# A change to a kernel

A Trainium2 kernel in Tile. Each change is traced through the code before it is run; then its result is given, and at the end why.

## The inputs

From the reference program:

~~~python
D_MODEL = 1024
BATCH = 1
SEQ = 1024
DEPTH = 1
N_MEM = 256
MAX_POS_OFFSET = 1024
BLOCK = 128
RMS_EPS = 1e-6
NEG_INF = -1e30
MLA_HEADS = 8
MLA_NOPE = 64
MLA_ROPE = 32
MLA_V = 64
MLA_QK_DIM = MLA_NOPE + MLA_ROPE
MLA_Q_RANK = 384
MLA_KV_RANK = 256
ROPE_THETA = 10000.0
MLA_WIDTH = MLA_HEADS * MLA_V
DIL_PAIRS = ((128, 1), (512, 4), (2048, 16))
DIL_GROUPS = 3
DIL_HEADS_PER_GROUP = 4
DIL_HEADS = DIL_GROUPS * DIL_HEADS_PER_GROUP
DIL_HEAD_DIM = 128
DIL_WIDTH = DIL_HEADS_PER_GROUP * DIL_HEAD_DIM
MEM_HEADS = 4
MEM_HEAD_DIM = 128
MEM_WIDTH = MEM_HEADS * MEM_HEAD_DIM
N_BRANCH = 3
D_FF = 2816
CONV_WIDTH = 3
OFF_Q = MLA_Q_RANK
OFF_KV = OFF_Q + MLA_KV_RANK
OFF_KR = OFF_KV + MLA_ROPE
OFF_DIL = OFF_KR + 3 * DIL_HEADS * DIL_HEAD_DIM
OFF_MEMQ = OFF_DIL + MEM_WIDTH
D_IN = OFF_MEMQ + N_BRANCH * D_MODEL
kernel_name = "hybrid_mla_dilated_memory_convffn"
_drawn_inputs = setup_inputs
def setup_inputs(seed: int = 0) -> dict:
    key = jax.random.key(seed)
    ks = jax.random.split(key, 24)
    f32 = jnp.float32
    def dense(k, fan_in, fan_out):
        return jax.random.normal(k, (DEPTH, fan_in, fan_out), f32) * fan_in ** -0.5
    def gain(k, n):
        return 1.0 + 0.05 * jax.random.normal(k, (DEPTH, n), f32)
    x = jax.random.normal(ks[0], (BATCH, SEQ, D_MODEL), f32)
    mem = jax.random.normal(ks[1], (BATCH, N_MEM, D_MODEL), f32)
    offset = jax.random.randint(ks[2], (BATCH, 1), 0, MAX_POS_OFFSET, dtype=jnp.int32)
    positions = (offset + jnp.arange(SEQ, dtype=jnp.int32)[None, :]).astype(jnp.int32)
    return {
        "x": x,
        "mem": mem,
        "positions": positions,
        "g_pre_mix": gain(ks[3], D_MODEL),
        "w_in": dense(ks[4], D_MODEL, D_IN),
        "b_gate": 0.1 * jax.random.normal(ks[5], (DEPTH, N_BRANCH * D_MODEL), f32),
        "mla_q_norm": gain(ks[6], MLA_Q_RANK),
        "w_uq": dense(ks[7], MLA_Q_RANK, MLA_HEADS * MLA_QK_DIM),
        "mla_kv_norm": gain(ks[8], MLA_KV_RANK),
        "w_ukv": dense(ks[9], MLA_KV_RANK, MLA_HEADS * (MLA_NOPE + MLA_V)),
        "g_mem": gain(ks[10], D_MODEL),
        "w_mem_kv": dense(ks[11], D_MODEL, 2 * MEM_WIDTH),
        "w_br_mla": dense(ks[12], MLA_WIDTH, D_MODEL),
        "w_br_dil": dense(ks[13], DIL_WIDTH, D_MODEL),
        "w_br_mem": dense(ks[14], MEM_WIDTH, D_MODEL),
        "w_o": dense(ks[15], D_MODEL, D_MODEL),
        "g_post_mix": gain(ks[16], D_MODEL),
        "g_pre_ffn": gain(ks[17], D_MODEL),
        "w_ffn_up": dense(ks[18], D_MODEL, 2 * D_FF),
        "conv_w": jax.random.normal(ks[19], (DEPTH, CONV_WIDTH, 2 * D_FF), f32) * CONV_WIDTH ** -0.5,
        "conv_b": 0.01 * jax.random.normal(ks[20], (DEPTH, 2 * D_FF), f32),
        "w_ffn_down": dense(ks[21], D_FF, D_MODEL),
        "g_post_ffn": gain(ks[22], D_MODEL),
    }
def setup_inputs(seed=0):
    import zlib
    import numpy as np
    out = dict(_drawn_inputs(seed))
    spreads = {}
    factors = {'mla_q_norm': 4.069, 'mla_kv_norm': 3.044, 'g_mem': 3.251, 'conv_b': 6.87}
    for name, (base, spread) in spreads.items():
        noise = np.random.default_rng([zlib.crc32(name.encode()), seed]).standard_normal(out[name].shape)
        drawn = base * np.exp(spread * noise) if base else spread * noise
        out[name] = __import__('jax').numpy.asarray(drawn.astype(out[name].dtype))
    for name, factor in factors.items():
        out[name] = (out[name] * factor).astype(out[name].dtype)
    return out
~~~

## The kernel

This version passes the check below. Parts that the changes do not touch are left out, as marked.

~~~python
import math
from contextlib import ExitStack, contextmanager
import numpy as np
import concourse.bass as bass
import concourse.tile as tile
from concourse import mybir
from concourse._compat import with_exitstack
F32 = mybir.dt.float32
F32R = mybir.dt.float32r
BF16 = mybir.dt.bfloat16
I32 = mybir.dt.int32
AF = mybir.ActivationFunctionType
OP = mybir.AluOpType
AX = mybir.AxisListType
PSUM = bass.MemoryType.PSUM
DRAM = bass.MemoryType.DRAM
P = 128
S = 1024
D = 1024
NB = S // P
KD = D // P
NMEM = 256
EPS = 1e-6
MASKED = -1e30
QR, KVR, ROPE = 384, 256, 32
MLA_H, NOPE, MLA_V = 8, 64, 64
QK = NOPE + ROPE
OFF_DIL = QR + KVR + ROPE
DIL_HG, DH = 4, 128
DILS = (1, 4, 16)
PERM = (1, 4, 8)
SPAN = 128
OFF_MEMQ = OFF_DIL + 3 * 3 * DIL_HG * DH
OFF_GATE = OFF_MEMQ + 512
D_FF = 2816
NF = D_FF // P
MAGIC = 1.5 * 2.0 ** 23
def _two_pi_pieces():
    out, left = [], 2.0 * math.pi
    for _ in range(3):
        m, e = math.frexp(left)
        piece = math.floor(m * 4096.0) / 4096.0 * 2.0 ** e
        out.append(piece)
        left -= piece
    return out
C_ID, C_E, C_ROPE, C_ONE, C_MASK, C_TAB, C_TAB2 = 0, 128, 256, 260, 264, 392, 904
C_N = 1032
def _constants():
# ... lines 49 to 68 left out
    c[:, C_ROPE] = np.tile(np.float32(10000.0) ** (-np.arange(16, dtype=np.float32) / np.float32(16)), 8)
    c[:, C_ONE] = 1.0
    return c
NPG, NWR, NWH, NP, NPT, NRP, NO4 = 13, 4, 4, 3, 4, 5, 8
BRANCHES = ((2, "w_br_mem"), (0, "w_br_mla"), (1, "w_br_dil"))
DIRECT = 3
GATES = [(n, c) for n in (2, 0, 1) for c in range(0, 8, 2)]
class Kern:
    def __init__(self, tc, ctx, ins, out):
        self.tc, self.nc, self.out = tc, tc.nc, out
        self.i = ins
        self.sb = ctx.enter_context(tc.tile_pool(name="sb", bufs=1))
        self.where = {}
        self.dr = ctx.enter_context(tc.tile_pool(name="dr", bufs=1, space=DRAM))
        self.n = 0
    def name(self, s):
        self.n += 1
        return f"{s}_{self.n}"
    def t(self, tag, bufs, shape, dt=F32):
        return self.where.get(tag, self.sb).tile(shape, dt, tag=tag, bufs=bufs, name=self.name(tag))
    def pg(self, shape=(P, 1024), dt=F32):
        return self.t("pg", NPG, list(shape), dt)
    def pp(self, shape=(P, 1024), dt=F32):
        return self.t("p", NP, list(shape), dt)
    def pt(self, shape=(P, 1024), dt=F32R):
        return self.t("pt", NPT, list(shape), dt)
    def arena(self, dt=F32R, shape=(P, 2, 1024), tag="ht"):
        return self.t(tag, {"ht": self.n_ht, "hx": 2, "hT": 5, "hU": 1, "hV": 2}[tag], list(shape), dt)
    def small(self, w=1, h=P):
        return self.t("sm", 24, [P, 16])[:h, :w]
    def junk(self):
        return self.t("y", 2, [P, 1024], BF16)
    def yst(self, shape=(P, 512)):
        return self.t("y", 2, list(shape))
    def ps(self, tag, shape=(P, 512)):
        if tag not in self.banks:
            tag = "f"
        bufs = self.banks[tag]
        return self.psum.tile(list(shape), F32, tag=tag, bufs=bufs, name=self.name(tag))
    def hi(self, out, src, scale=1.0):
        self.nc.scalar.activation(out, src, AF.Copy, scale=float(scale))
    def lo(self, out, src, hi, scale=1.0, eng=None):
        h = hi.bitcast(F32)
        if scale == 1.0:
            (eng or self.nc.vector).tensor_tensor(out, src, h, op=OP.subtract)
        else:
            self.nc.vector.scalar_tensor_tensor(out, src, float(scale), h, op0=OP.mult, op1=OP.subtract)
    def split(self, hi, lo, src, scale=1.0, eng=None):
        self.hi(hi, src, scale)
        self.lo(lo, src, hi, scale, eng)
    def mm3(self, out, l, r, start, stop):
        mm = self.nc.tensor.matmul
        mm(out, l[0], r[0], start=start, stop=False)
        mm(out, l[0], r[1], start=False, stop=False)
        mm(out, l[1], r[0], start=False, stop=stop)
    def load(self, dst, src, q=None):
        self.last_load = (q or self.nc.sync).dma_start(dst, src)
        return self.last_load
    def w_cols(self, w, c0, n=256, k=KD, eng=None, page=False):
        kp = 1024 // n
        his, los = [], []
        for k0 in range(0, k, kp):
            kk = min(kp, k - k0)
            raw = self.pg((P, kk, n)) if page else self.t("wr", NWR, [P, kk, n])
            self.load(raw, w[k0 * P:(k0 + kk) * P, c0:c0 + n].rearrange("(k p) c -> p k c", p=P))
            h = self.t("wh", NWH, [P, kk, n], F32R)
            l = self.t("wl", NWH, [P, kk, n], F32R)
            self.split(h, l, raw, eng=eng if k0 else None)
            his.append(h)
            los.append(l)
        def get(kk, m0, m):
            return tuple(t[kk // kp][:, kk % kp, m0:m0 + m] for t in (his, los))
        return get
# ... lines 142 to 155 left out
    def bcast(self, vec, n=1024):
        return bass.AP(tensor=vec.tensor, offset=vec.offset, ap=[[0, P], [1, n]])
    def norm_rows(self, out, x, g, eng=None):
        nc = self.nc
        ss = self.small()
        nc.scalar.activation(self.junk(), x, AF.Square, accum_out=ss)
        r = self.rstd(ss, 1, D)
        if eng is None:
            nc.vector.scalar_tensor_tensor(out, x, r, g, op0=OP.mult, op1=OP.mult)
        else:
            nc.scalar.activation(out, x, AF.Copy, scale=r)
            eng.tensor_tensor(out, out, g, op=OP.mult)
    def transposed(self, xn, dsts):
        nc = self.nc
        for q in range(2):
            tp = self.ps("t", (P, 4, P))
            for c in range(4):
                nc.tensor.transpose(tp[:, c, :], xn[:, (4 * q + c) * P:(4 * q + c + 1) * P], self.ident)
            for c0, n, hi, lo in dsts:
                if 4 * q <= c0 < 4 * q + 4:
                    self.split(hi, lo, tp[:, c0 - 4 * q:c0 - 4 * q + n, :])
    def consts(self):
        nc = self.nc
        c = self.sb.tile([P, C_N], F32, tag="cst", bufs=1, name="cst")
        one = self.small()
        nc.vector.memset(one, 1.0)
        nc.scalar.activation(one, one, AF.Sqrt)
        self.load(c[:, :P], self.i["const"][:, :P], nc.gpsimd)
        self.cst = c
        self.ident = c[:, C_ID:C_ID + P]
        self.mask = c[:, C_MASK:C_MASK + P]
    def params(self):
# ... lines 188 to 190 left out
        par = self.sb.tile([P, 208], F32, tag="par", bufs=1, name="par")
# ... lines 192 to 210 left out
    def rope_table(self):
        nc = self.nc
        e = nc.vector
        w = self.pg((P, 8, P))
        a, b, n1, c = (w[:, j, :] for j in range(4))
        col = lambda k: self.cst[:, C_ROPE + k:C_ROPE + k + 1]
        pos = self.pg((P, P), I32)
        src = self.i["positions"]
        self.load(pos, bass.AP(tensor=src.tensor, offset=src.offset, ap=[[P, NB], [0, 16], [1, P]]))
# ... lines 220 to 237 left out
        self.tD = self.dr.tile([2, 16, S], F32, name="tD")
        for j in range(2):
            nc.sync.dma_start(self.tD[j].rearrange("f (b t) -> b f t", b=NB), sc[:, j, :])
    def rope_rows(self, j, c0, n, reps):
        t = self.tD[j]
        return bass.AP(tensor=t.tensor, offset=t.offset + c0, ap=[[0, reps], [S, 16], [1, n]])
    def feature_unit(self, w, m0, rhs, k=KD, m=P):
        for half in range(2):
            u = self.ps("u")
            for kk in range(k):
                self.mm3(u[:m], w(kk, m0, m), [r(kk, half) for r in rhs], kk == 0, kk == k - 1)
            yield half, u
    def new_h(self):
        self.hQ = {(x, y): [self.arena(shape=(P, 4, 512), tag="hx" if (x, y) == (0, 1) else "ht") for _ in range(2)]
                   for x in range(2) for y in range(2)}
        self.hT = [lambda k, half, hl=hl: self.hQ[k // 4, half][hl][:, k % 4, :] for hl in range(2)]
    def startup(self):
        nc, i = self.nc, self.i
        gm, gp = self.pg(), self.pg()
        mT = [[self.pt((P, 4, NMEM)) for _ in range(2)] for _ in range(2)]
        xs = [self.pp(), self.pp()]
        ss = self.small(2)
        for b in range(2):
# ... lines 261 to 273 left out
        def loads(b0):
            for b in (b0, b0 + 1):
                xl.append(self.pp() if b in (2, 4) else self.pg())
                self.load(xl[-1], i["x"][b * P:(b + 1) * P, :])
        def norms(b0):
            ss = self.small(2)
            for a in range(2):
                nc.scalar.activation(self.junk(), xl[b0 + a], AF.Square, accum_out=ss[:, a:a + 1])
            r = self.rstd(ss, 2, D)
            for a in range(2):
                x = xl[b0 + a]
                if a:
                    nc.scalar.activation(x, x, AF.Copy, scale=r[:, a:a + 1])
                    nc.gpsimd.tensor_tensor(x, x, gp, op=OP.mult)
                else:
                    nc.vector.scalar_tensor_tensor(x, x, r[:, a:a + 1], gp, op0=OP.mult, op1=OP.mult)
        def blocks(b0):
            for q in range(4):
                tp = self.ps("t", (P, 2, 2 * P))
                for k in range(2):
                    for a in range(2):
                        nc.tensor.transpose(tp[:, k, a * P:(a + 1) * P], xl[b0 + a][:, (2 * q + k) * P:(2 * q + k + 1) * P],
                                            self.ident)
                sl = slice(b0 % 4 * P, (b0 % 4 + 2) * P)
                k = slice(2 * (q % 2), 2 * (q % 2) + 2)
                self.split(*[t[:, k, sl] for t in self.hQ[q // 2, b0 // 4]], tp)
        self.mk = [self.pg((P, 4, NMEM), F32R) for _ in range(2)]
        self.mv = [self.pg((P, 2, 512), F32R) for _ in range(2)]
        ws = [self.w_cols(i["w_mem_kv"], 0)]
        loads(0)
        for c in range(4):
            w = ws.pop()
            if c < 3:
                ws.append(self.w_cols(i["w_mem_kv"], 256 * (c + 1), eng=nc.gpsimd))
                loads(2 * c + 2)
            norms(2 * c)
            if c < 2:
                for j in range(2):
                    u = self.ps("u")
                    for k in range(KD):
                        self.mm3(u[:, :NMEM], w(k, j * P, P), [mem(0, k, 0, NMEM), mem(1, k, 0, NMEM)], k == 0, k == KD - 1)
                    h = 2 * c + j
                    self.split(self.mk[0][:, h, :], self.mk[1][:, h, :], u[:, :NMEM])
            else:
                for kt in range(2):
# ... lines 319 to 324 left out
    def spill_h(self):
        self.hD = self.dr.tile([4, P, 4, 512], F32, name="hD")
        for x in range(2):
            for hl in range(2):
                self.nc.gpsimd.dma_start(self.hD[2 * x + hl], self.hQ[x, 0][hl].bitcast(F32))
    def spill_T(self):
        self.tTD = self.dr.tile([8, P, 4, 512], F32, name="tTD")
        B = {q: [[t[:, 2 * j:2 * j + 2, :] for j in range(2)] for t in self.hQ[q]] for q in self.hQ}
        T = self.winograd_rhs(B, lambda n: [[self.pg((P, 2, 512), F32R) for _ in range(2)] for _ in range(2)], True, True)
    def reload_h(self, ahead, pairs):
        T = {n: [None] * 2 for n in range(1, 5)}
        for n in (1, 2, 4, 3):
            for hl in range(2):
                T[n][hl] = self.arena(shape=(P, 4, 512), tag="hV" if n == 1 else "hU" if (n, hl) == (3, 1) else "hT")
        for x in range(2):
            self.hQ[x, 0] = [self.arena(shape=(P, 4, 512)) for _ in range(2)]
        def sums(n, hl):
            return self.load(T[n][hl].bitcast(F32), self.tTD[2 * (n - 1) + hl])
        def quarters(x):
            for hl in range(2):
                for j in range(2):
                    i = self.load(self.hQ[x, 0][hl][:, 2 * j:2 * j + 2].bitcast(F32),
                                  self.hD[2 * x + hl][:, 2 * j:2 * j + 2])
            return i
        for n, hl in ((1, 0), (1, 1), (2, 0), (4, 0), (4, 1), (2, 1)):
            i = sums(n, hl)
        with self.tc.issue_after(i.ins):
            sums(3, 0)
            i = quarters(0)
        with self.tc.issue_after(i.ins):
            raw = [ahead(two) for two in pairs]
        with self.tc.issue_after(self.last_load.ins):
            sums(3, 1)
            quarters(1)
        of = lambda t: [lambda k, hl=hl: t[hl][:, k, :] for hl in range(2)]
        self.B = {"B11": of(self.hQ[0, 0]), "B21": of(self.hQ[1, 0]), "B22": of(self.hQ[1, 1]),
                  **{f"T{n}": of(T[n]) for n in T}}
        return raw
    def pair_scores(self, q, k):
        s = self.ps("s", (P, 2, 256))
        for a in range(2):
            self.mm3(s[:, a, :], [q[0][a], q[1][a]], [k[0][a], k[1][a]], True, True)
        return s
    def mem_branch(self):
        nc, i = self.nc, self.i
        self.yD = self.dr.tile([3, 4, P, S], F32, name="yD")
        ws = [self.w_cols(i["w_in"], OFF_MEMQ + 256 * c) for c in range(2)]
        for c, w in enumerate(ws):
            if c == 1:
                self.spill_T()
            for j in range(2):
                h = 2 * c + j
                q = [self.pg(dt=F32R) for _ in range(2)]
                for half, u in self.feature_unit(w, j * P, self.hT):
                    sl = slice(512 * half, 512 * half + 512)
                    self.split(q[0][:, sl], q[1][:, sl], u, DH ** -0.5)
                for pr in range(4):
                    qs = [[q[hl][:, (2 * pr + a) * P:(2 * pr + a + 1) * P] for a in range(2)] for hl in range(2)]
                    ks = [[self.mk[hl][:, h, :]] * 2 for hl in range(2)]
                    s = self.pair_scores(qs, ks)
                    nm, den, ri = self.small(2), self.small(2), self.small(2)
                    nc.vector.tensor_reduce(nm, s, axis=AX.X, op=OP.max, negate=True)
                    p = self.pp((P, 2, 256))
                    for a in range(2):
                        nc.scalar.activation(p[:, a, :], s[:, a, :], AF.Exp, bias=nm[:, a:a + 1], accum_out=den[:, a:a + 1])
# ... lines 390 to 393 left out
                    for kt in range(2):
                        for a in range(2):
                            nc.tensor.transpose(tp[:, kt, a, :], p[:, a, kt * P:(kt + 1) * P], self.ident)
                    pT = [self.pt((P, 2, 2 * P)) for _ in range(2)]
                    tv = tp.rearrange("p k a q -> p k (a q)")
                    self.split(pT[0], pT[1], tv)
                    if pr % 2 == 0:
                        o = self.ps("o")
                    for kt in range(2):
                        self.mm3(o[:, 256 * (pr % 2):256 * (pr % 2) + 256],
                                 [self.mv[hl][:, kt, h * P:(h + 1) * P] for hl in range(2)],
                                 [pT[hl][:, kt, :] for hl in range(2)], kt == 0, kt == 1)
                    if pr % 2 == 1:
                        y = self.yst()
                        nc.scalar.copy(y, o)
                        nc.gpsimd.dma_start(self.yD[1, h][:, 512 * (pr // 2):512 * (pr // 2) + 512], y)
    def latents(self):
        nc, i = self.nc, self.i
        craw = [None] * 5
        self.cT = [[None] * 5 for _ in range(2)]
        def unit(j, w, m0, st):
            craw[j] = self.pg()
            for half, u in self.feature_unit(w, m0, self.hT):
                sl = slice(512 * half, 512 * half + 512)
                nc.scalar.copy(craw[j][:, sl], u)
                if j in (0, 3):
                    nc.scalar.activation(st[:, sl], u, AF.Square)
                else:
                    sq = self.yst()
                    nc.scalar.activation(sq, u, AF.Square)
                    nc.vector.tensor_tensor(st[:, sl], st[:, sl], sq, op=OP.add)
        def norm(js, st, dim):
            ss, so = self.small(8), self.ps("o")
            for b in range(NB):
                nc.tensor.matmul(so[:, b:b + 1], st[:, b * P:(b + 1) * P], self.cst[:, C_ONE:C_ONE + 1],
                                 start=b == 0, stop=True, skip_group_check=True)
            nc.vector.tensor_copy(ss, so[:, 0:8])
            rs = self.rstd(ss, 8, dim)
            for j in js:
                for hl in range(2):
                    self.cT[hl][j] = self.pg(dt=F32R)
            for half in range(2):
                bc = self.ps("t")
# ... lines 437 to 440 left out
                for j in js:
                    nc.vector.scalar_tensor_tensor(craw[j][:, sl], craw[j][:, sl], self.g_c[:, j:j + 1], bc,
                                                   op0=OP.mult, op1=OP.mult)
                    self.split(self.cT[0][j][:, sl], self.cT[1][j][:, sl], craw[j][:, sl])
        st = self.pp()
        w = self.w_cols(i["w_in"], 0)
        unit(0, w, 0, st)
        unit(1, w, P, st)
        w = self.w_cols(i["w_in"], 256, n=P)
        unit(2, w, 0, st)
        norm((0, 1, 2), st, QR)
        st = self.pp()
        w = self.w_cols(i["w_in"], QR)
        unit(3, w, 0, st)
        unit(4, w, P, st)
        raw = self.t("wr", NWR, [P, 8, ROPE])
        self.load(raw, i["w_in"][:, QR + KVR:OFF_DIL].rearrange("(k p) c -> p k c", p=P))
        wkr = self.t("wh", NWH, [P, 8, P], F32R)
        for d0 in (0, 64):
            self.split(wkr[:, :, d0:d0 + 32], wkr[:, :, d0 + 32:d0 + 64], raw)
        T = self.t("wr", NWR, [P, 1024])
        for j in range(2):
            self.load(T[64 * j:64 * j + 64], self.rope_rows(j, 0, S, 4))
        self.kpe = [self.pg(dt=F32R) for _ in range(2)]
        r = slice(64, 128)
        for half in range(2):
            sl = slice(512 * half, 512 * half + 512)
            u = self.ps("u")
            for k in range(KD):
                for hl in range(2):
                    nc.tensor.matmul(u, wkr[:, k, :], self.hT[hl](k, half), start=k == hl == 0,
                                     stop=k == KD - 1 and hl == 1)
            tmp = self.yst()
            nc.vector.tensor_tensor(tmp, u, T[:, sl], op=OP.mult)
            kp = self.ps("u")
            nc.tensor.matmul(kp, self.cst[:, C_E:C_E + P], tmp, start=True, stop=True)
            self.split(self.kpe[0][r, sl], self.kpe[1][r, sl], kp[r])
        self.cq = [lambda k, half, hl=hl: self.cT[hl][k][:, 512 * half:512 * half + 512] for hl in range(2)]
        self.ckv = [lambda k, half, hl=hl: self.cT[hl][3 + k][:, 512 * half:512 * half + 512] for hl in range(2)]
        self.mla_wq()
        norm((3, 4), st, KVR)
    def mla_wq(self):
        i = self.i
        self.wqs = []
        for k in range(3):
            raw = self.t("wr", NWR, [P, 8, QK])
            self.load(raw, i["w_uq"][k * P:(k + 1) * P, :].rearrange("p (h c) -> p h c", c=QK))
            w = [self.t(t, NWH, [P, 8, P], F32R) for t in ("wh", "wl")]
            self.split(w[0][:, :, :QK], w[1][:, :, :QK], raw)
            self.split(w[0][:, :, QK:], w[1][:, :, QK:], raw[:, :, NOPE:])
            self.wqs.append(w)
        self.qT = self.pg()
        self.nc.gpsimd.memset(self.qT[:NOPE], 1.0)
        for j in range(2):
            self.load(self.qT[64 + 32 * j:96 + 32 * j], self.rope_rows(j, 0, S, 2))
    def mla_start(self):
        nc, i = self.nc, self.i
        self.oD = self.dr.tile([2, MLA_H * MLA_V, S], F32, name="oD")
        self.den = self.t("den", 1, [P, MLA_H, NB])
        self.kA, self.qA, self.vA = [[self.arena(tag=t) for _ in range(2)] for t in ("hx", "ht", "ht")]
        for a in range(2):
            for hl in range(2):
                self.load(self.kA[a][64:128, hl, :].bitcast(F32), self.kpe[hl].bitcast(F32)[64:128, :])
        nc.scalar.activation(self.small(), self.ident[:, :1], AF.Exp)
        self.wkv = self.mla_wkv(0)
# ... lines 506 to 509 left out
    def mla(self):
        for h in range(MLA_H):
            for m in range(4):
                p = self.mla_scores(h, m)
                self.mla_pair(h, m, p)
                if m == 1:
                    if h == 2:
                        self.wkv = self.mla_wkv(1)
                    if 0 < h < MLA_H - 1:
                        self.mla_q(h + 1)
            if h + 1 < MLA_H and h % 2 == 1:
                self.mla_k(h + 1)
            if h == 3:
                self.mla_v(1)
        self.nc.vector.reciprocal(self.den, self.den)
    def mla_wkv(self, hf):
        i = self.i
        raw = self.t("wr", NWR, [P, 2, 512])
        self.load(raw, i["w_ukv"][:, 512 * hf:512 * hf + 512].rearrange("(k p) c -> p k c", p=P))
        wkv = [self.t("wh", NWH, [P, 2, 2, 256], F32R), self.t("wl", NWH, [P, 2, 2, 256], F32R)]
        for k in range(2):
            ov = [w[:, k].rearrange("p t (h d) -> p h t d", d=64) for w in wkv]
            self.split(ov[0], ov[1], raw[:, k, :].rearrange("p (h t d) -> p h t d", t=2, d=64))
        return wkv
    def mla_v(self, hf):
        wkv = self.wkv
        pages = [self.vA[j // 2][:, j % 2, :] for j in range(4)]
        if hf == 1:
            pages[:2] = [self.pg(dt=F32R) for _ in range(2)]
        v = [p.rearrange("p (b h c) -> p b h c", b=2, c=P) for p in pages]
        n = 2
        for b2 in range(8 // n):
            u = self.ps("u", (P, n, 256))
            for a in range(n):
                b = n * b2 + a
                for k in range(2):
                    self.mm3(u[:, a, :], [self.cT[hl][3 + k][:, b * P:(b + 1) * P] for hl in range(2)],
                             [wkv[hl][:, k, 1, :] for hl in range(2)], k == 0, k == 1)
            for a in range(0, n, 2):
                d = v[(n * b2 + a) // 2]
                self.split(d[:, :, :, :64], d[:, :, :, 64:], u[:, a:a + 2, :].rearrange("p b (h c) -> p b h c", c=64))
        self.v = v
    def mla_k(self, h):
        m1 = 64 * (h % 4)
        wk = lambda k, m0, m: tuple(self.wkv[hl][:, k, 0, m1:m1 + m] for hl in range(2))
        for half, u in self.feature_unit(wk, 0, self.ckv, k=2):
            sl = slice(512 * half, 512 * half + 512)
            for a in range(2):
                self.split(self.kA[a][0:64, 0, sl], self.kA[a][0:64, 1, sl], u[64 * a:64 * a + 64])
    def mla_q(self, h):
        q = self.qA[h % 2]
        w = lambda k, m0, m: tuple(self.wqs[k][hl][:, h, :] for hl in range(2))
        for half, u in self.feature_unit(w, 0, self.cq, k=3):
            sl = slice(512 * half, 512 * half + 512)
            y = self.yst()
            self.nc.vector.tensor_tensor(y, u, self.qT[:, sl], op=OP.mult)
            self.split(q[:, 0, sl], q[:, 1, sl], y)
    def mla_scores(self, h, m):
# ... lines 568 to 571 left out
        for a in range(2):
            b = 2 * m + a
            L = P * (b + 1)
# ... lines 575 to 585 left out
            nc.vector.tensor_reduce(nm, sv, axis=AX.XY, op=OP.max, negate=True)
            p = self.pp() if a == 0 else self.t("wr", NWR, [P, 1024])
            nc.scalar.activation(p[:, :L].rearrange("p (c w) -> p c w", c=nch), sv, AF.Exp, bias=nm,
                                 accum_out=self.den[:, h, b:b + 1])
            ptile.append(p)
        return ptile
    def mla_pair(self, h, m, ptile):
# ... lines 593 to 595 left out
        for j2 in range(nk // 2):
# ... lines 597 to 602 left out
            if last:
                e = self.pt((P, 2, 3, P))
                self.split(e[:, 0], e[:, 1], tp[:, :3, :])
                rhs += [e[:, :, 0:2, :], e[:, :, 2, :]]
            else:
                e = self.pt((P, 2, 2, 2, P))
                tv = tp.rearrange("p (j a) q -> p j a q", j=2)
                self.split(e[:, :, 0], e[:, :, 1], tv)
                rhs += [e[:, 0], e[:, 1]]
        o = self.ps("o", (P, 2, 2, P))
        for j in range(nk):
            nc.tensor.matmul(o if j < nk - 1 else o[:, :, 1, :], self.v[j // 2][:, j % 2, h % 4, :], rhs[j],
                             start=j == 0, stop=j == nk - 1, skip_group_check=True)
        y = self.t("yo", 3, [P, 2, P])
        nc.scalar.copy(y, o[:, 0])
        nc.vector.tensor_tensor(y, y, o[:, 1], op=OP.add)
        nc.gpsimd.dma_start(self.oD[:, 64 * h:64 * h + 64, 256 * m:256 * m + 256], y.rearrange("p a q -> p (a q)"))
    def perm(self, ap, g):
        if g == 0:
            return ap
        return ap.rearrange("p (r l) -> p l r", r=PERM[g])
    def dilated(self):
        self.dD = self.dr.tile([3, 4, P, S], F32, name="dD")
        self.aD = self.dr.tile([3, 4, S], F32, name="aD")
        self.st = [self.t(f"st{g}", 1, [P, 8, 8]) for g in range(3)]
        heads = [(g, 2 * hp + j) for hp in range(2) for g in range(3) for j in range(2)]
        todo = [(part, g, h) for g, h in heads for part in range(3)]
        pairs = [todo[j:j + 2] for j in range(0, len(todo), 2)]
        ahead = lambda two: self.in_weights([OFF_DIL + ((part * 3 + g) * DIL_HG + h) * DH for part, g, h in two])
        raw = self.reload_h(ahead, pairs[:2])
        done = []
        for i, (g, h) in enumerate(heads):
            while len(done) < 3 * i + 3:
                n = len(done) // 2
                pages = [self.t("rp", NRP, [P, 1024]) for _ in range(2)]
                if n == len(raw):
                    raw.append(ahead(pairs[n]))
                self.winograd(raw[n], self.B, self.t("S", 1, [P, 2, 4, P]), self.t("tt", 1, [P, 2, 512]), *pages,
                              [PERM[g1] for _, g1, _ in pairs[n]])
                done += pages
            if i == len(heads) - 1:
                self.gates_start()
            self.dil_head(g, h, *done[3 * i:3 * i + 3])
    def in_weights(self, cols):
        raw = []
        for kh in range(2):
            r = self.t("wr", NWR, [P, 4, 2, P])
            for j, c in enumerate(cols):
                self.load(r[:, :, j, :], self.i["w_in"][kh * 512:(kh + 1) * 512, c:c + P].rearrange("(k p) c -> p k c", p=P))
            raw.append(r)
        return raw
    def dil_head(self, g, h, q, k, v):
# ... lines 655 to 658 left out
        W = P if g == 2 else 256
# ... lines 660 to 730 left out
    def dil_stats(self):
        nc = self.nc
        sD = self.dr.tile([3, S, 8], F32, name="sD")
        self.sn = []
        for g in range(3):
            nc.sync.dma_start(sD[g].rearrange("(t i) c -> i t c", i=P), self.st[g])
            d = self.t(f"sn{g}", 1, [P, 8, 8])
            r = PERM[g]
            for j in range(r):
                src = sD[g].rearrange("(j b l) c -> j l b c", j=r, b=8)[j]
                nc.sync.dma_start(d[j:P:r] if r > 1 else d, src)
            self.sn.append(d)
# ... lines 743 to 746 left out
        tt = nc.vector.tensor_tensor
        tt(z, m[0], m[1], op=OP.min)
        tt(z, z, m[2], op=OP.min)
# ... lines 750 to 753 left out
        tt(z, m[0], dn[0], op=OP.mult)
# ... lines 755 to 764 left out
    def dil_rows(self, sa):
        nc = self.nc
        for g in range(3):
            r = PERM[g]
            tp = self.ps("t")
            nc.tensor.transpose(tp[:32, :P], sa[g].rearrange("p h b -> p (h b)"), self.ident)
            y = self.yst()
            nc.scalar.copy(y[:32, :P].rearrange("p (j l) -> p j l", j=r), tp[:32, :P].rearrange("p (l j) -> p j l", j=r))
            for h in range(4):
                nc.scalar.dma_start(self.aD[g, h].rearrange("(j b l) -> b j l", j=r, b=NB),
                                    y[8 * h:8 * h + 8, :P].rearrange("b (j l) -> b j l", j=r))
    def dil_load(self, g, h):
        a, o = [self.t("o4", NO4, [P, 1024]) for _ in range(2)]
        self.load(a, bass.AP(tensor=self.aD.tensor, offset=self.aD[g, h].offset, ap=[[0, P], [1, S]]))
        self.load(o, self.dD[g, h])
        return a, o
    def dil_out(self, g, h, a, o):
        nc = self.nc
        nc.vector.tensor_tensor(a, o, a, op=OP.mult)
        if g == 0:
            self.tot = a
        else:
            tot = self.tot.rearrange("p (l r) -> p l r", r=PERM[g])
            nc.gpsimd.tensor_tensor(tot, tot, self.perm(a, g), op=OP.add)
        if g == 2:
            nc.gpsimd.dma_start(self.yD[0, h], self.tot)
# ... lines 791 to 808 left out
    def gate_weights(self, p):
        n, c = GATES[p]
        return self.in_weights([OFF_GATE + n * D + P * (c + j) for j in range(2)])
    def gate_pair(self, p, raw, us):
        nc = self.nc
        n, c = GATES[p]
        marks = self.winograd(raw, self.B, self.t("S", 1, [P, 2, 4, P]), self.t("tt", 1, [P, 2, 512]), *us)
        for j, u in enumerate(us):
            f = n * 8 + c + j
            nc.scalar.activation(u, u, AF.Sigmoid, bias=self.b_gate[:, f:f + 1])
            nc.scalar.dma_start(self.gD[n, c + j], u)
        return marks
    def gates_start(self):
        self.gD = self.dr.tile([3, KD, P, S], F32, name="gD")
        self.gate_pair(0, self.gate_weights(0), [self.t("rp", NRP, [P, 1024]) for _ in range(2)])
    def all_gates(self):
        tc = self.tc
        units = [(g, h) for h in range(4) for g in range(3)]
        ao, sa = {}, None
        self.dil_stats()
        raw = self.gate_weights(1)
        for p in range(1, len(GATES)):
            us = [self.t("gp", 3, [P, 1024]) for _ in range(2)]
            mid, last, end = self.gate_pair(p, raw, us)
            raw = self.gate_weights(p + 1) if p + 1 < len(GATES) else None
            if p == 1:
                with tc.issue_after(last):
                    sa = self.dil_weights()
            if p == 2:
                with tc.issue_after(end):
                    self.dil_rows(sa)
            for x, mark in enumerate((mid, last)):
                u = 2 * (p - 4) + x
                if 0 <= u < 12:
                    with tc.issue_after(mark):
                        self.dil_out(*units[u], *ao.pop(u))
            for u in (2 * (p - 2), 2 * (p - 2) + 1):
                if 0 <= u < 12:
                    ao[u] = self.dil_load(*units[u])
            if p in (1, 2, 9, 10):
                self.mla_out(p - 1 if p < 3 else p - 7)
    def merge(self):
        nc, i = self.nc, self.i
        acc = [None] * KD
        steps = [(n, c) for n in range(3) for c in range(KD)]
        wb = {}
        for x, (n, c) in enumerate(steps):
            br, name = BRANCHES[n]
            if c % 2 == 0:
                wb[0] = self.w_cols(i[name], P * c, k=4)
            if c == 0:
                yT = [[], []]
                if n == 0:
                    acc[0] = self.pg()
                for k in range(4):
                    src = self.pg() if n == 0 else self.t("wr", NWR, [P, 1024])
                    self.load(src, self.yD[(2, 0, 1)[br], k])
                    if n == 2:
                        h, l = self.pg(dt=F32R), self.pt()
                    else:
                        h = self.arena()
                        h, l = h[:, 0, :], h[:, 1, :]
                    self.split(h, l, src)
                    yT[0].append(h)
                    yT[1].append(l)
            gt = self.pp()
            self.load(gt, self.gD[br, c])
            if n == 0 and c > 0:
                acc[c] = self.pg()
            for half, u in self.feature_unit(wb[0], (c % 2) * P, [lambda k, half, hl=hl: yT[hl][k][:, 512 * half:512 * half + 512]
                                                                for hl in range(2)], k=4):
                sl = slice(512 * half, 512 * half + 512)
                if n == 0:
                    nc.vector.tensor_tensor(acc[c][:, sl], gt[:, sl], u, op=OP.mult)
                else:
                    nc.vector.tensor_tensor(gt[:, sl], gt[:, sl], u, op=OP.mult)
                    eng = nc.gpsimd if n == 1 else nc.vector
                    eng.tensor_tensor(acc[c][:, sl], acc[c][:, sl], gt[:, sl], op=OP.add)
        self.mrg = [[[None] * 4 for _ in range(2)] for _ in range(2)]
        for c in range(KD):
            for half in range(2):
                m = [self.mrg[hl][half] for hl in range(2)]
                if c % 2 == 0:
                    for hl in range(2):
                        m[hl][c // 2] = (self.pg((P, 2, 512), F32R) if half == 0 else
                                         self.t(("wh", "wl")[hl], NWH, [P, 2, 512], F32R))
                self.split(m[0][c // 2][:, c % 2, :], m[1][c // 2][:, c % 2, :], acc[c][:, 512 * half:512 * half + 512])
    def out_proj(self):
# ... lines 897 to 907 left out
        self.xD = self.dr.tile([S, D], F32, name="xD")
        self.h2 = [[[None] * 4 for _ in range(2)] for _ in range(2)]
        def products(b):
            half, bb = b // 4, b % 4
            u = [self.ps("u") for _ in range(2)]
            for h in range(2):
                for k in range(KD):
                    self.mm3(u[h], [self.mrg[hl][half][k // 2][:, k % 2, bb * P:(bb + 1) * P] for hl in range(2)],
                             [wo[hl][k // 2][:, k % 2, 512 * h:512 * h + 512] for hl in range(2)], k == 0, k == KD - 1)
            return u
# ... lines 918 to 939 left out
        def turn(b, hn):
            half, bb = b // 4, b % 4
            sl = slice(bb * P, (bb + 1) * P)
            self.transposed(hn, [(2 * cp, 2, self.h2[0][half][cp][:, :, sl], self.h2[1][half][cp][:, :, sl])
                                 for cp in range(4)])
# ... lines 945 to 951 left out
    def winograd_rhs(self, B, new, paged=False, spill=False):
        nc = self.nc
        T = {n: new(n) for n in (1, 3, 2, 4)}
        v, g = nc.vector.tensor_tensor, nc.gpsimd.tensor_tensor
        for j in range(2):
            def whole(t, x, y, tt):
                tt(t, B[x, y][0][j].bitcast(F32), B[x, y][1][j].bitcast(F32), op=OP.add)
            def parts(n, t):
                self.split(T[n][0][j], T[n][1][j], t)
                if spill:
                    for hl in range(2):
                        nc.gpsimd.dma_start(self.tTD[2 * (n - 1) + hl][:, 2 * j:2 * j + 2, :], T[n][hl][j].bitcast(F32))
# ... lines 964 to 981 left out
    def up_weights(self, f):
        raw = []
        for kh in range(2):
            r = self.t("wr", NWR, [P, 4, 2, P])
            for gv in range(2):
                c0 = gv * D_FF + f * P
                self.load(r[:, :, gv, :], self.i["w_ffn_up"][kh * 512:(kh + 1) * 512, c0:c0 + P]
                          .rearrange("(k p) c -> p k c", p=P))
            raw.append(r)
        return raw
    def variant(self, src):
        self.nv = getattr(self, "nv", 0) + 1
        tag, bufs = self.variants[self.nv % len(self.variants)]
        w = self.t(tag, bufs, [P, 2, 4, P], F32R)
        self.split(w[:, 0], w[:, 1], src)
        return w
# ... lines 998 to 1011 left out
    def winograd(self, raw, B, S, tt, ug, uv, order=(1, 1)):
        nc = self.nc
        A = {(gv, kh): raw[kh][:, :, gv, :] for gv in range(2) for kh in range(2)}
        x, z, y, v = [self.ps("f") for _ in range(4)]
        u2, p5 = tt[:, 0, :], tt[:, 1, :]
        def seen(t, r):
            return t if r == 1 else t.rearrange("p (l r) -> p l r", r=r)
        def to(gv, half):
            t, r = (ug, uv)[gv], order[gv]
            n = 512 // r
            return t[:, 512 * half:512 * half + 512] if r == 1 else \
                t.rearrange("p (r l) -> p l r", r=r)[:, half * n:half * n + n, :]
        og, ov = order
        def product(out, src, b, start=True):
            w = self.variant(src)
            for k in range(4):
                l, r = [w[:, hl, k, :] for hl in range(2)], [B[b][hl](k) for hl in range(2)]
                for n, (a, c) in enumerate(((0, 0), (0, 1), (1, 0))):
                    i = nc.tensor.matmul(out, l[a], r[c], start=start and k == n == 0, stop=k == 3 and n == 2,
                                         skip_group_check=True)
            return i.ins
        pt, vt = nc.gpsimd.tensor_tensor, nc.vector.tensor_tensor
        pt(S[:, 0], A[1, 0], A[1, 1], op=OP.add)
        pt(S[:, 1], S[:, 0], A[0, 0], op=OP.subtract)
        product(x, A[0, 0], "B11")
        nc.scalar.copy(u2, x)
        product(z, S[:, 0], "T1")
        nc.scalar.copy(p5, z)
        pt(S[:, 0], A[0, 1], S[:, 1], op=OP.subtract)
        product(y, S[:, 1], "T2")
        vt(u2, u2, y, op=OP.add)
        pt(A[1, 0], A[0, 0], A[1, 0], op=OP.subtract)
        product(z, S[:, 0], "B22", False)
        mid = vt(to(0, 1), seen(u2, og), seen(z, og), op=OP.add)
# ... lines 1046 to 1048 left out
        last = vt(to(1, 0), seen(u2, ov), seen(v, ov), op=OP.add)
        pt(to(1, 1), to(1, 1), seen(p5, ov), op=OP.add)
        end = product(x, A[0, 1], "B21", False)
        nc.scalar.copy(to(0, 0), seen(x, og))
        return mid.ins, last.ins, end
    def ffn_up(self):
        nc = self.nc
        self.actD = self.dr.tile([NF, P, S], F32, name="actD")
        w2, w1, w0, cb = self.conv[2], self.conv[1], self.conv[0], self.conv[3]
        q = lambda x, y: [[self.h2[hl][y][2 * x + j] for j in range(2)] for hl in range(2)]
        def tiles(n):
            t = [self.arena(shape=(P, 4, 512)) for _ in range(2)]
            return [[t[hl][:, 2 * j:2 * j + 2] for j in range(2)] for hl in range(2)]
        def winograd(f):
            S, tt, ug, uv = self.pg((P, 2, 4, P)), self.pp((P, 2, 512)), self.pg(), self.pg()
            self.winograd(self.up_weights(f), B, S, tt, ug, uv)
            return ug, uv
        for f in range(NF):
            if f == DIRECT:
                B = self.winograd_rhs({(x, y): q(x, y) for x in range(2) for y in range(2)}, tiles)
            zs = []
            for gv, u in enumerate(self.up_direct(f) if f < DIRECT else winograd(f)):
                n = gv * NF + f
                z = self.pp()
                nc.scalar.activation(z, u, AF.Identity, scale=w2[:, n:n + 1], bias=cb[:, n:n + 1])
                nc.vector.scalar_tensor_tensor(z[:, 1:], u[:, :S - 1], w1[:, n:n + 1], z[:, 1:], op0=OP.mult, op1=OP.add)
# ... lines 1075 to 1079 left out
    def ffn_down(self):
# ... lines 1081 to 1084 left out
        seen = set()
        ring = ["wh", "wl", "pt"]
        def part(src):
            self.nv = (self.nv + 1) % 3
            tag = ring[self.nv]
            w = self.t(tag, NPT if tag == "pt" else NWH, [P, 2, 512], F32R)
            self.split(w[:, 0], w[:, 1], src)
            return w
# ... lines 1093 to 1110 left out
        for kc in (4, 3, 4):
            A = {x: [] for x in (11, 12, 21, 22)}
            B = {x: [] for x in (11, 12, 21, 22)}
            Sv, Tv = [], []
            for j in range(kc):
                f = 2 * (k0 + j)
                a, w = [self.pg(), self.pg()], [self.pg(), self.t("wr", NWR, [P, 1024])]
                for r in range(2):
                    self.load(a[r], self.actD[f + r])
# ... lines 1120 to 1160 left out
            if last:
                g = self.pg()
                self.load(g, self.bcast(i["g_post_ffn"]))
                product(A[12], B[21], "C11", order=1)
            k0 += kc
        ys = [self.pp(), self.pp(), self.pp(), self.t("wr", NWR, [P, 1024])]
        for z in (self.arena(F32), self.arena(F32)):
            ys += [z[:, 0], z[:, 1]]
        ys, xs = ys[4:] + ys[:4], []
        for b in (4, 5, 6, 7, 0, 1, 2, 3):
            x1 = self.pg()
            self.load(x1, self.xD[b * P:(b + 1) * P, :])
            xs.append(x1)
# ... lines 1174 to 1176 left out
        def square(b, h, d):
            nc.scalar.activation(self.junk()[:, :512], acc[col[b // 4][h]][:, b % 4], AF.Square, accum_out=d)
        def times_g(b, h, e):
            e.tensor_tensor(ys[b][:, half[h]], acc[col[b // 4][h]][:, b % 4], g[:, half[h]], op=OP.mult)
        def finish(b, h, r, e=False):
            y, x1 = ys[b][:, half[h]], xs[b][:, half[h]]
            if e:
                nc.scalar.activation(y, y, AF.Copy, scale=r)
                gt(y, y, x1, op=OP.add)
            else:
                nc.vector.scalar_tensor_tensor(y, y, r, x1, op0=OP.mult, op1=OP.add)
            nc.sync.dma_start(self.out[b * P:(b + 1) * P, half[h]], y)
# ... lines 1189 to 1207 left out
            for h in (0, 1):
                finish(b, h, r)
    def phase(self, **banks):
        self.banks = banks
        return self.tc.tile_pool(name=self.name("ps"), bufs=1, space=PSUM, reuse_waits="tile")
    @contextmanager
    def room(self, *tags):
        with ExitStack() as pools:
            before = dict(self.where)
            for tag in tags:
                self.where[tag] = pools.enter_context(self.tc.tile_pool(name=self.name("room"), bufs=1, reuse_waits="tile"))
            yield
            self.where = before
    def run(self):
        self.consts()
        self.n_ht = 6
        with self.room("ht"):
            with self.room("pg", "wh", "wl"), self.room("hx", "p", "pt", "yo"):
                with self.phase(u=3, s=2, t=2, o=1) as self.psum:
                    self.startup()
                    self.spill_h()
                    self.params()
                    self.rope_table()
                    self.mem_branch()
                    self.latents()
                    self.mla_start()
                with self.phase(u=1, s=2, t=2, o=1) as self.psum:
                    self.mla()
            self.variants = [("wv", 3)]
            with self.room("hT", "hU", "hV", "wv", "S", "tt"):
                with self.room("rp", "p2", "e", "ks", "qs", "vs"), self.phase(f=4, s=1, t=2, o=1) as self.psum:
                    self.dilated()
                with self.room("o4", "gp"), self.phase(f=8) as self.psum:
                    self.all_gates()
        self.n_ht = 8
        self.variants = [("wh", NWH), ("wl", NWH)]
        with self.room("ht", "pg", "pt", "wh", "wl", "p"), self.phase(f=8) as self.psum:
            self.merge()
            self.out_proj()
            self.ffn_up()
            self.ffn_down()
@with_exitstack
def kernel_body(ctx: ExitStack, tc: tile.TileContext, *args):
    ins = dict(zip(_INS + ["const"], args[:-1]))
    for n in _INS:
        ins[n] = ins[n][0]
    Kern(tc, ctx, ins, args[-1][0]).run()
_INS = ["x", "mem", "positions", "g_pre_mix", "w_in", "b_gate", "mla_q_norm", "w_uq", "mla_kv_norm", "w_ukv",
        "g_mem", "w_mem_kv", "w_br_mla", "w_br_dil", "w_br_mem", "w_o", "g_post_mix", "g_pre_ffn", "w_ffn_up",
        "conv_w", "conv_b", "w_ffn_down", "g_post_ffn"]
_OUTS = [((1, 1024, 1024), "float32")]
def kernel(**inputs):
# ... lines 1260 to 1263 left out
    for name in _INS + ["const"]:
        a = _constants() if name == "const" else np.ascontiguousarray(inputs[name])
        arrays[f"in_{name}_dram"] = a
        args.append(nc.dram_tensor(f"in_{name}_dram", a.shape, mybir.dt.from_np(a.dtype), kind="ExternalInput").ap())
    for n, (shape, dtype) in enumerate(_OUTS):
        args.append(nc.dram_tensor(f"out_{n}_dram", shape, mybir.dt.from_np(np.dtype(dtype)), kind="ExternalOutput").ap())
    with tile.TileContext(nc, schedule_with_timeline_sim=True) as tc:
        kernel_body(tc, *args)
    r = _run(nc, [arrays], core_ids=[0])
# ... lines 1273 to 1275 left out
~~~

## The check

Each version is built for the chip and then run in the instruction-level simulator with its race detector on. The run must end, and the outputs must be finite and agree with the reference within bounds. A version can fail by a data race, a semaphore race, a deadlock, NaN or inf, wrong values, a read of memory that it has not written, or a refusal by the build. The simulator fills memory that was never written with NaN and refuses most reads of bytes that still belong to an earlier tile. Tile gives a tile its slot at its first write; tiles of one tag take their slots in the order in which the code first writes them, while other ready work may be reordered; a deadlock over slots is found when the kernel is built. The race detector takes semaphore waits and drains, with what follows from them, as order. Queue order serves between TensorE's matmuls and transposes, except in the row-tile case below; on another engine it does not order a compute instruction's write after an earlier compute instruction's read, whatever the distance. It also counts as data races, when nothing orders them, two engines on one PSUM bank and 32-partition quadrant, reads included; two matmuls from different row tiles of one tiling mode into one bank and quadrant; and two Pool instructions in which different Q7 cores both read or both write the same 16 partitions, the cores being counted from each operand's start partition. A wait on an engine's compute instruction covers its earlier compute instructions. Most reads of SBUF or PSUM bytes last written under another tensor's name are refused, padding included.

## Change 1, to the kernel above

~~~diff
--- before.py
+++ after.py
@@ -87,7 +87,7 @@
     def t(self, tag, bufs, shape, dt=F32):
         return self.where.get(tag, self.sb).tile(shape, dt, tag=tag, bufs=bufs, name=self.name(tag))
     def pg(self, shape=(P, 1024), dt=F32):
-        return self.t("pg", NPG, list(shape), dt)
+        return self.t("pg", self.n_pg, list(shape), dt)
     def pp(self, shape=(P, 1024), dt=F32):
         return self.t("p", NP, list(shape), dt)
     def pt(self, shape=(P, 1024), dt=F32R):
@@ -297,7 +297,7 @@
                 sl = slice(b0 % 4 * P, (b0 % 4 + 2) * P)
                 k = slice(2 * (q % 2), 2 * (q % 2) + 2)
                 self.split(*[t[:, k, sl] for t in self.hQ[q // 2, b0 // 4]], tp)
-        self.mk = [self.pg((P, 4, NMEM), F32R) for _ in range(2)]
+        self.mk = [self.t("vx", 2, [P, 4, NMEM], F32R) for _ in range(2)]
         self.mv = [self.pg((P, 2, 512), F32R) for _ in range(2)]
         ws = [self.w_cols(i["w_mem_kv"], 0)]
         loads(0)
@@ -346,10 +346,9 @@
                     i = self.load(self.hQ[x, 0][hl][:, 2 * j:2 * j + 2].bitcast(F32),
                                   self.hD[2 * x + hl][:, 2 * j:2 * j + 2])
             return i
-        for n, hl in ((1, 0), (1, 1), (2, 0), (4, 0), (4, 1), (2, 1)):
+        for n, hl in ((1, 0), (1, 1), (2, 0), (4, 0), (4, 1), (3, 0), (2, 1)):
             i = sums(n, hl)
         with self.tc.issue_after(i.ins):
-            sums(3, 0)
             i = quarters(0)
         with self.tc.issue_after(i.ins):
             raw = [ahead(two) for two in pairs]
@@ -461,7 +460,7 @@
         T = self.t("wr", NWR, [P, 1024])
         for j in range(2):
             self.load(T[64 * j:64 * j + 64], self.rope_rows(j, 0, S, 4))
-        self.kpe = [self.pg(dt=F32R) for _ in range(2)]
+        self.kpe = [self.t("vx", 2, [P, 1024], F32R) for _ in range(2)]
         r = slice(64, 128)
         for half in range(2):
             sl = slice(512 * half, 512 * half + 512)
@@ -535,7 +534,7 @@
         wkv = self.wkv
         pages = [self.vA[j // 2][:, j % 2, :] for j in range(4)]
         if hf == 1:
-            pages[:2] = [self.pg(dt=F32R) for _ in range(2)]
+            pages[:2] = [self.t("vx", 2, [P, 1024], F32R) for _ in range(2)]
         v = [p.rearrange("p (b h c) -> p b h c", b=2, c=P) for p in pages]
         n = 2
         for b2 in range(8 // n):
@@ -1220,9 +1219,9 @@
             self.where = before
     def run(self):
         self.consts()
-        self.n_ht = 6
+        self.n_ht, self.n_pg = 6, NPG - 2
         with self.room("ht"):
-            with self.room("pg", "wh", "wl"), self.room("hx", "p", "pt", "yo"):
+            with self.room("vx", "pg", "wh", "wl"), self.room("hx", "p", "pt", "yo"):
                 with self.phase(u=3, s=2, t=2, o=1) as self.psum:
                     self.startup()
                     self.spill_h()
@@ -1234,12 +1233,12 @@
                 with self.phase(u=1, s=2, t=2, o=1) as self.psum:
                     self.mla()
             self.variants = [("wv", 3)]
-            with self.room("hT", "hU", "hV", "wv", "S", "tt"):
+            with self.room("hU", "hT", "hV", "wv", "S", "tt"):
                 with self.room("rp", "p2", "e", "ks", "qs", "vs"), self.phase(f=4, s=1, t=2, o=1) as self.psum:
                     self.dilated()
                 with self.room("o4", "gp"), self.phase(f=8) as self.psum:
                     self.all_gates()
-        self.n_ht = 8
+        self.n_ht, self.n_pg = 8, NPG
         self.variants = [("wh", NWH), ("wl", NWH)]
         with self.room("ht", "pg", "pt", "wh", "wl", "p"), self.phase(f=8) as self.psum:
             self.merge()
~~~

### Trace

1. The diff, hunk by hunk.
 - `pg`: the slot count of tag "pg" becomes `self.n_pg` instead of `NPG` (13).
 - `startup`: `mk`, two tiles [P,4,256] F32R of 4 KiB per partition, moves from "pg" to a new tag "vx" with 2 slots.
 - `reload_h`: `sums(3, 0)` moves from inside the first `issue_after` block to before `sums(2, 1)`.
 - `latents`: `kpe`, two tiles [P,1024], moves from "pg" to "vx".
 - `mla_v`: for `hf == 1` the two pages move from "pg" to "vx".
 - `run`, first part: `n_pg` is `NPG - 2` = 11, and a room "vx" opens before "pg".
 - `run`, later: the room order becomes "hU", "hT", "hV", and `n_pg` returns to 13 before the last rooms.

2. Is `n_pg` defined before its first read? `self.n_ht, self.n_pg = 6, NPG - 2` stands after `consts()`, whose printed lines use only `self.sb.tile`, `small` and `load`. The first `pg` is `gm, gp = self.pg(), self.pg()` in `startup`. The name exists by then. The value 13 is set before the last rooms, where `merge` begins.

3. Space. Room "vx" takes 2 x 4 KiB = 8 KiB and "pg" takes 11 x 4 = 44 KiB. The sum of 52 KiB equals the former 13 x 4. Swapping "hU" (1 slot of 8 KiB) with "hT" changes addresses but not the total.

4. Do the users of "vx" collide? The first writes in code order are `mk` (two, startup), `kpe` (two, latents) and the pages of `mla_v(1)` (two, at h = 3). `mk` is last read by `pair_scores` in `mem_branch`, which comes before `latents`. `kpe` is last read by the loads into `self.kA[a][64:128, hl, :]` in `mla_start`, before `mla`. Those loads need the two "hx" slots, held by `hQ[0,1]`, whose printed readers finish with the `feature_unit` calls and the rope product in `latents`. No reader of `kpe` waits on a page of `mla_v(1)`, so each pair can follow the other. Shapes and dtypes are unchanged, and 4 KiB fits each slot.

5. Startup with 11 "pg" slots. Named tiles are `gm`, `gp`, two of `mv`, and x blocks 0, 1, 3, 5, 6, 7 (`self.pp() if b in (2, 4)`), which makes 10 even if none is released. The printed part fits.

6. `mem_branch` and `spill_T`. Formerly 13 slots less `mk` and `mv` left 9. Now 11 less `mv` also leaves 9 for `q` and the T tiles. While `mk` lives, nothing is lost. The body of `winograd_rhs` is partly left out, but its supply here is the same.

7. `latents`, first norm. `craw[0..2]` are 3 tiles, and `norm((0, 1, 2), st, QR)` adds `cT[hl][j]` for three j and two hl, six tiles, giving 9. `craw[0..2]` are released afterwards, since later readers take `cT`. Six remain.

8. `latents`, second half, in first-write order. `unit(3...)` and `unit(4...)` write `craw[3]` and `craw[4]`, bringing the count to 8. `kpe` now sits in "vx". `self.mla_wq()` is called before the second norm and does `self.qT = self.pg()` followed by `self.nc.gpsimd.memset(self.qT[:NOPE], 1.0)`, making 9. Then `norm((3, 4), st, KVR)` creates four more: `for j in js: for hl in range(2): self.cT[hl][j] = self.pg(dt=F32R)`. The full demand is 6 + 2 + 1 + 4 = 13 against 11 slots.

9. Can reordering close the gap? The loop runs half 0 with j = 3, then j = 4. With j = 3, `self.split(self.cT[0][j][:, sl], self.cT[1][j][:, sl], craw[j][:, sl])` first writes `cT[0][3]` and `cT[1][3]`: 11 slots, full. The first write of `cT[0][4]` must wait. The second half of j = 3 is not a first write in "pg", and its `bc` can take the other of the two "t" banks, so it may run ahead of the blocked write. That would release `craw[3]`, leaving 10, and `cT[0][4]` takes the 11th slot.

10. The next first write is `cT[1][4]`. `lo` forms it as `tensor_tensor(out, src, h, op=OP.subtract)` with `src` = `craw[4]` and `h` = `cT[0][4]`. So `craw[4]` must be alive at that write. The holders are then:
 - `cT` for j = 0, 1, 2: six tiles;
 - `cT` for j = 3: two tiles;
 - `cT[0][4]`: one tile;
 - `craw[4]`: one tile;
 - `qT`: one tile.
 These are 11 tiles, and `cT[1][4]` is the 12th.

11. Can any of the 11 be released before that write?
 - `cT[.][0..2]` are read through `self.cq` in `mla_q(h + 1)` up to h + 1 = 7, and `qT` is read there by `tensor_tensor(y, u, self.qT[:, sl], op=OP.mult)`. Both need the scores of the heads before, because `qA[h % 2]` is rewritten only after earlier readers, and the scores need `kA`.
 - `kA` rows 0:64 come from `mla_k`, whose `self.ckv` with k = 0, 1 reads `cT[hl][3]` and `cT[hl][4]`, including the unwritten `cT[1][4]`.
 - `cT[.][3]` has readers in `mla_k` and `mla_v`, in accumulation groups that also read `cT[1][4]`.
 - `craw[4]` is read by the blocked subtraction itself.
 The wait closes on itself. Lines 437 to 440 stand between `bc = self.ps("t")` and the loop; the visible tile creations and reads already give the count of 12.

12. Did the version before have the room? With 13 slots the same point held `kpe` too: 6 + 2 + 2 + 1 + 2 = 13 after `cT[1][3]`. The kA loads depend on `kpe` and the "hx" slots only, not on this norm, so `kpe` could be released and its two slots serve `cT[0][4]` and `cT[1][4]`. The moved `kpe` was thus lending its slots to this norm. Counting only `mla_v(1)`, where 10 + 1 = 11 fit, misses this peak.

13. Remaining places. In `reload_h` the "hT" tiles are (2,0), (4,0), (4,1), (3,0), (2,1): five tiles for five slots. (1,·) go to "hV" and (3,1) to "hU". Every DMA source is a DRAM tile written in `spill_T`, so moving `sums(3, 0)` alters only issue order. "hU" now overlays the "vx" area and may wait longer for the `mla_v(1)` pages. The rooms use `reuse_waits="tile"`, and no printed reader of those pages needs "hU".

14. Weighing. Spaces, the users of "vx" and the reload order close. The shortage in the second norm of `latents` holds on every schedule, since 12 "pg" tiles must coexist in 11 slots. The forecast is a slot deadlock found while the kernel is built, before any data question arises.

Verdict before the run: it deadlocks (chance of passing: 4 in 100).

### Result

The version deadlocked.

~~~text
DeadlockException: Deadlock detected!
Tile pg_400_2023 (needed by I-2034, InstTensorTensor from kernel.py::113) is waiting for a slot of tag 'pg' of pool 'room_4' (bufs=11); all of that tag's slots are held by pg_348_1752, pg_349_1753, pg_350_1754, pg_351_1755, pg_352_1756, pg_353_1757, pg_366_1854, pg_391_1995, pg_397_2020, pg_398_2021, pg_399_2022.
Tile u_421_2133 (needed by I-2134, InstMatmult from kernel.py::121) is waiting for a slot of tag 'u' of pool 'ps_11' (bufs=3); all of that tag's slots are held by u_418_2096, u_419_2107, u_420_2118.
If the tiles on a line above must be live at the same time, raise bufs= for their tag or give some of them another tag.
  line 1269, in kernel: with tile.TileContext(nc, schedule_with_timeline_sim=True) as tc:
~~~

## Trying a fix

Steps 9 to 11 found it: bufs=11 is `n_pg`, the waiting pg_400 is `cT[1][4]`, and the held pg_391 is `qT`. A repair can remove one holder before that write; allocating `qT` after the norm does so and keeps the "vx" layout and count.

~~~diff
--- before.py
+++ after.py
@@ -477,6 +477,6 @@
         self.cq = [lambda k, half, hl=hl: self.cT[hl][k][:, 512 * half:512 * half + 512] for hl in range(2)]
         self.ckv = [lambda k, half, hl=hl: self.cT[hl][3 + k][:, 512 * half:512 * half + 512] for hl in range(2)]
+        norm((3, 4), st, KVR)
         self.mla_wq()
-        norm((3, 4), st, KVR)
     def mla_wq(self):
         i = self.i
~~~

At the write of `cT[1][4]` the holders become six earlier `cT` tiles, the four new ones and `craw[4]`: 11 of 11, with `craw[3]` released as the message shows. `qT` then takes the slot of `craw[4]`, again 11. The norm needs none of the weights or "wr", "wh" and "wl" tiles of `mla_wq`, and space is unchanged. The risk left is a later deadlock or reuse fault around the overlaid "hU" and "hT" rooms; it looks small. Chance of passing: 86 in 100.

The patched version passed the check.

The run confirms that 11 "pg" slots suffice once `qT` is first written after the second norm, and no later deadlock or reuse fault showed; it was in the simulator, not on a chip. The patch cures the fault and keeps every line of the change. It gives up starting the loads and splits of `mla_wq` ahead of that norm in code order. Moving only the `qT` lines into `mla_start`, ahead of the first use of `qT`, would be another place to mend; it was not run.

## Why change 1 failed

The message shows a first write that waits for a slot of its tag while all of them are held. No order of the instructions helps when each holder has a reader that needs the waiting tile, directly or through other instructions, or is read by the blocked instruction itself. Before the change `kpe` stood in "pg" and could hand its two slots to this norm once the `kA` loads had read it. That covered the early `qT`.

On a chip. The build stops while the instructions are being ordered, so no program exists and nothing reaches a chip.

The trace in hindsight. The forecast was right and by the real cause. Step 10 decided it, and the message bears out its count. Step 9 is borne out too: `craw[3]` had been released, since only one tile of the pair is among the holders. Step 11 closed the cycle through `ckv` and `cq`. Step 13 is wrong that every DMA source in `reload_h` is a DRAM tile written in `spill_T`: `quarters` loads from `self.hD`, which `spill_h` writes, and the weight loads read `w_in`. The moved `sums(3, 0)` does read `tTD`, so this does not touch the verdict. Steps 5, 6 and 13 touch left-out lines, and the claim in step 13 that "hU" overlays the "vx" area is a guess about placement. The patched version keeps the "vx" tag, the 11 slots, the room order and the `reload_h` order, and it passes, which settles those doubts for the check.

To carry over. When a change lowers a tag's slot count and moves some tiles to a tag of their own, recount every later peak of the old tag: a moved tile that was released early may have been lending its slot. Count at the instruction that first-writes the last tile, with its own inputs held.
